# A change to a kernel

A Trainium2 kernel in raw Bass. Each change is traced through the code before it is run; then its result is given, and at the end why.

## The inputs

From the reference program:

~~~python
D_MODEL = 1024
BATCH = 1
SEQ = 256
DEPTH = 2
CTX_LEN = 256
GRID_W = 64
Q_BLOCK = 128
ROPE_THETA = 10000.0
EPS = 1e-6
MLA_HEADS = 6
MLA_Q_RANK = 256
MLA_KV_RANK = 128
MLA_NOPE = 64
MLA_ROPE = 32
MLA_V = 64
MLA_WIDTH = MLA_HEADS * MLA_V
GQA_HEADS = 6
GQA_KV_HEADS = 2
GQA_HEAD_DIM = 64
GQA_WIDTH = GQA_HEADS * GQA_HEAD_DIM
CONV_CH = 256
CONV_K = 31
MIX_WIDTH = MLA_WIDTH + GQA_WIDTH + CONV_CH
L_MLA_KV = 0
L_MLA_KR = L_MLA_KV + MLA_KV_RANK
L_GQA_K = L_MLA_KR + MLA_ROPE
L_GQA_V = L_GQA_K + GQA_KV_HEADS * GQA_HEAD_DIM
KV_COLS = L_GQA_V + GQA_KV_HEADS * GQA_HEAD_DIM
OFF_MLA_Q = 0
OFF_KV = OFF_MLA_Q + MLA_Q_RANK
OFF_GQA_Q = OFF_KV + KV_COLS
OFF_CONV = OFF_GQA_Q + GQA_WIDTH
OFF_GATE = OFF_CONV + 2 * CONV_CH
IN_COLS = OFF_GATE + MIX_WIDTH
N_MIXERS = 3
DA_HEADS = 8
DA_HEAD_DIM = 64
DA_V_DIM = 2 * DA_HEAD_DIM
ROPE_F = DA_HEAD_DIM // 4
FN_GROUPS = 8
FN_GROUP_DIM = D_MODEL // FN_GROUPS
HY_ORDER = 2
HY_EMB = 33
HY_BANDS = (HY_EMB - 1) // 2
def setup_inputs(seed=0):
    out = dict(first_inputs(seed))
    for name, value in second_inputs(seed + 1).items():
        if name != "x":
            out[name + "_2"] = value
    return out
def setup_inputs(seed=0):
    import zlib
    import numpy as np
    out = dict(_drawn_inputs(seed))
    spreads = {}
    factors = {'ctx': 3.001,
     'norm_w': 5.288,
     'b_mod': 4.539,
     'mla_q_norm': 7.526,
     'mla_kv_norm': 8.0,
     'gqa_q_norm': 8.0,
     'gqa_k_norm': 8.0,
     'conv_dw_b': 8.0,
     'conv_ln_w': 8.0,
     'conv_ln_b': 8.0,
     'conv_pw_b': 8.0,
     'norm1_g_2': 8.0,
     'norm2_g_2': 3.69,
     'attn_lq1_2': 5.543,
     'attn_lk1_2': 8.0,
     'attn_subln_g_2': 8.0,
     'fnet_b_o_2': 7.095,
     'final_g_2': 2.839}
    for name, (base, spread) in spreads.items():
        noise = np.random.default_rng([zlib.crc32(name.encode()), seed]).standard_normal(out[name].shape)
        drawn = base * np.exp(spread * noise) if base else spread * noise
        out[name] = __import__('jax').numpy.asarray(drawn.astype(out[name].dtype))
    for name, factor in factors.items():
        out[name] = (out[name] * factor).astype(out[name].dtype)
    return out
~~~

## The kernel

This version passes the check below. Parts that the changes do not touch are left out, as marked.

~~~python
from contextlib import ExitStack
import math
import numpy as np
import concourse.bass as bass
from concourse import mybir
F32 = mybir.dt.float32
F32R = mybir.dt.float32r
I32 = mybir.dt.int32
U32 = mybir.dt.uint32
ALU = mybir.AluOpType
ACT = mybir.ActivationFunctionType
AX_X = mybir.AxisListType.X
P = 128
D = 1024
KT = D // P
LAT = 256
# ... lines 17 to 31 left out
EXPERTS = 8
SLOTS = 96
GROUPS = SLOTS // 32
OVER = 5
# ... lines 36 to 38 left out
RING = 4
FRONT_RING = 3
MOE_RING = 8
# ... lines 42 to 52 left out
FILL = [[(0, 2), (1, 0), (1, 1)], [(1, 2), (2, 0), (2, 1)], [(2, 4), (2, 5), (3, 0), (3, 1), (3, 2)]]
NORM_FILL = {2: [(2, 2)], 3: [(2, 3)], 4: [(3, 3)], 5: [(3, 4)], 6: [(3, 5)]}
# ... lines 55 to 108 left out
def weight_chunks(a):
    def cols(w, c0, c1):
        return [(w[:, c0:c1].rearrange("(k p) n -> p k n", p=P), c1 - c0, 0)]
    def mods(parts):
        out = []
        for m, part in parts:
            w = (a["w_mod"][0], a["w_mod"][1], a["ada_w_2"][0], a["ada_w_2"][1])[m]
            out += [(f"mod{m}.{c}", cols(w, 512 * c, 512 * c + 512)) for c in (2 * part, 2 * part + 1)]
        return out
# ... lines 118 to 127 left out
    qkv = [(f"qkv{c}", cols(a["attn_w_qkv_2"][0], 512 * c, 512 * c + 512)) for c in range(6)]
    wo = [(f"wo{c}", cols(a["attn_w_o_2"][0], 512 * c, 512 * c + 512)) for c in range(2)]
    ff = []
    for c in range(FF_CHUNKS):
        ff.append((f"w1.{c}", cols(a["ff_w1_2"][0], 512 * c, 512 * c + 512)))
        ff.append((f"w3.{c}", cols(a["ff_w3_2"][0], 512 * c, 512 * c + 512)))
# ... lines 134 to 140 stand in the diff
    chunks = weight_chunks(a)
    index = {}
    for i, (name, _) in enumerate(chunks):
        index.setdefault(name, []).append(i)
# ... lines 145 to 151 stand in the diff
    used_last[FRONT_RING] = front
    for i in range(front, len(chunks)):
        slots.append(min(used_last, key=used_last.get))
        used_last[slots[i]] = use_rank(i)
    landed_at, earlier, total, loads = [], [], [0] * RING, [0] * RING
    for i, (_, parts) in enumerate(chunks):
        earlier.append(loads[slots[i]])
        loads[slots[i]] += 1
        total[slots[i]] += 16 * len(parts)
        landed_at.append(total[slots[i]])
    moe_slots = list(range(RING, LATE_SLOT)) + sorted(used_last, key=used_last.get) + [LATE_SLOT]
    with ExitStack() as ctx:
        def sb(name, shape, dt=F32):
            return ctx.enter_context(nc.sbuf_tensor(name, shape, dt))
        def sem(name):
            return ctx.enter_context(nc.semaphore(name))
        S_SCRATCH = 21400
        with ExitStack() as under:
            ring, H, modrow, scratch = [under.enter_context(nc.sbuf_tensor(name, shape, F32)) for name, shape in (
                ("ring", [P, RING * SLOT]), ("H", [P, KT, TOK]), ("modrow", [P, 2, 512]), ("scratch", [P, S_SCRATCH]))]
            X = under.enter_context(nc.sbuf_tensor("X", [P, KT, TOK], F32))
        ring_r, H_r, modrow_r, scratch_r = [sb(name, shape, F32R) for name, shape in (
            ("ring_r", [P, RING * SLOT]), ("H_r", [P, KT * TOK]), ("modrow_r", [P, KT, P]), ("scratch_r", [P, S_SCRATCH]))]
# ... lines 175 to 217 left out
        UP = view(14848, 2, 2, ROW)
# ... lines 219 to 245 left out
        FF_SUM = sb("ff_sum", [P, 3, LAT])
# ... lines 247 to 254 left out
        M0 = (MOE_RING - RING) * SLOT
        H2T = view(M0, 2, D)
        HIDDEN_T = [view(M0 + 2048 + 1536 * i, GROUPS, (4, 3)[i] * P) for i in range(2)]
        ROUTED = view(M0 + 2048, 512)
        flat = "p k t -> p (k t)"
        SIL = H[:, :, :].rearrange(flat)[:, 0:1536].rearrange("p (n c) -> p n c", n=GROUPS)
        HIDDEN = H[:, :, :].rearrange(flat)[:, 1536:3072].rearrange("p (n c) -> p n c", n=GROUPS)
        QUARTER = H[:, :, :].rearrange(flat)[:, 3072:3328]
        HE = modrow[:, :, :].rearrange("p a n -> p (a n)")[:, 0:KT * SLOTS].rearrange("p (k s) -> p k s", k=KT)
        slot_gate = sb("slot_gate", [P, 1])
        slot_next = sb("slot_next", [P, 2])
        slot_row = sb("slot_row", [P, 1], I32)
        result_row = sb("result_row", [P, 1], I32)
        PICK = sb("pick", [P, 2, SLOTS])
        OF_SLOT = sb("of_slot", [P, 2, 3])
        RESULT = H2T[:, 1, :]
        result_rows = nc.dram_tensor("result_rows", (1 + 2 * LAT, D), F32).ap()
# ... lines 272 to 277 stand in the diff
        R0 = M0 + 2048 + 1536 + 1152
        LG = view(R0, 2, 8)
        MX = view(R0 + 16, 2, 8)
# ... lines 281 to 292 left out
        SELR = view(R0 + 170, OVER)
        LISTF = view(R0 + 176, 32)
        OF_EXPERT = sb("of_expert", [P, 2, EXPERTS, 2])
# ... lines 296 to 302 stand in the diff
        rot = tab[:, T_ROT:T_ROT + P]
        rot32 = tab[64:96, T_ROT32:T_ROT32 + 32]
        cos, sin = tab[:, T_COS:T_COS + LAT], tab[:, T_SIN:T_SIN + LAT]
# ... lines 306 to 308 left out
        silu_bank = sem("silu_bank")
        silu_done = sem("silu_done")
        mult_bank = sem("mult_bank")
        mult_done = sem("mult_done")
        turned = sem("turned")
        tokens_ready = sem("tokens_ready")
        tokens_taken = sem("tokens_taken")
        select_ready = sem("select_ready")
        select_taken = sem("select_taken")
        gate_set = sem("gate_set")
        down_taken = sem("down_taken")
        quarter_ready = sem("quarter_ready")
        rows_turned = sem("rows_turned")
        weights_landed = [sem(f"weights_landed{s}") for s in range(MOE_RING)]
        weights_used = [sem(f"weights_used{s}") for s in range(MOE_RING)]
# ... lines 324 to 345 left out
        rope_ready = sem("rope_ready")
# ... lines 347 to 367 left out
        pick_ready = sem("pick_ready")
# ... lines 369 to 375 left out
        slot_rows_ready = sem("slot_rows_ready")
# ... lines 377 to 380 left out
        result_stored = sem("result_stored")
        gate_row_stored = sem("gate_row_stored")
        wide_landed = sem("wide_landed")
        chosen_landed = [sem(f"chosen_landed{tt}") for tt in range(2)]
        sum_ready = sem("sum_ready")
# ... lines 386 to 391 stand in the diff
            return TOK if l == 0 else LAT
        def streams(n):
            return [(s, s * LAT, (s + 1) * LAT) for s in range(n // LAT)]
        def attention_steps(units, fill, rope=0):
            sent = 0
            for s in range(units + 3):
# ... lines 398 to 412 left out
                if due:
                    yield "mod first", fill[sent]
# ... lines 415 to 443 left out
        WIDE = (512, 384)
# ... lines 445 to 482 left out
        HALVES1 += [(f"qkv{c}", 0, 256 * half, 256 * half + 256) for c in range(4) for half in range(2)]
        HALVES1 += [(f"qkv{c}", 0, None, half) for c in (4, 5) for half in range(2)]
        OUT1, LAYER1, QKV1 = 11, 15, 30
        WO1 = len(HALVES1)
        HALVES1 += [(f"wo{c}", 0, 256 * half, 256 * half + 256) for c in range(2) for half in range(2)]
# ... lines 488 to 502 left out
            return ring_r[:, o:o + rows * width].rearrange("p (k n) -> p k n", k=rows)
        SPLIT_BEFORE = SPLIT1 + len(FF_HALVES)
        assert len(moe_order()) == 3 * MOE_RING
# ... lines 506 to 511 stand in the diff
        def row(v):
            return v.rearrange("(a d) -> a d", a=1)
        small_loads = [(rows[r:r + src.shape[0], :], src) for r, src in (
# ... lines 515 to 517 left out
            (R_BMOD, a["b_mod"].rearrange("l (r d) -> (l r) d", d=D)),
            (R_ADA, a["ada_b_2"].rearrange("l (r d) -> (l r) d", d=D)))]
        small_loads += [(srows[r:r + src.shape[0], :], src) for r, src in (
# ... lines 521 to 536 left out
        def _(sp):
            sp.dma_start(xin[:, 0:2, :], a["x"][0].rearrange("(t p) d -> p t d", p=P)).then_inc(x_landed, 16)
            sp.dma_start(xin[:, 2:4, :], a["ctx"][0].rearrange("(t p) d -> p t d", p=P)).then_inc(x_landed, 16)
            for i, (_, parts) in enumerate(chunks):
                s = slots[i]
                if earlier[i]:
                    sp.wait_ge(weights_used[s], earlier[i])
                if s == FRONT_RING and earlier[i] == 1:
                    sp.wait_ge(hi_used, WO1)
                if i == len(FIRST) * 2 + 1:
                    sp.dma_start(tab[:, T_FRONT:T_ALL], table[:, T_FRONT:T_ALL]).then_inc(table_rest_landed, 16)
                    for dst, src in late_loads:
                        sp.dma_start(dst, src).then_inc(late_landed, 16)
                for src, width, off in parts:
                    k = src.shape[1]
                    dst = ring[:, s * SLOT + off:s * SLOT + off + k * width].rearrange("p (k n) -> p k n", k=k)
                    sp.dma_start(dst, src).then_inc(weights_landed[s], 16)
            def pass_loads(e, it):
                for c, (kind, st, q) in enumerate(moe_order()):
                    s = moe_slots[c % MOE_RING]
                    sp.wait_ge(weights_used[s], it * 3 + (used_base[s] + c // MOE_RING))
                    sp.dma_start(moe_slot(s, kind, st), moe_source(kind, e, st, q)).then_inc(weights_landed[s], 16)
            with sp.Fori(0, EXPERTS) as e:
                pass_loads(e, e)
            sp.wait_ge(list_ready, 1)
            extra = sp.value_load(LIST[0:1, L_EXTRA:L_EXTRA + 1], min_val=0, max_val=OVER)
            with sp.If(extra > 0):
                with sp.Fori(0, extra) as r:
                    expert = sp.value_load(LIST[0:1, bass.ds(r + EXPERTS, 1)], min_val=0, max_val=EXPERTS - 1)
# ... lines 566 to 569 left out
        def _(pool):
            for dst, src in small_loads[1::2]:
                pool.dma_start(dst, src).then_inc(vectors2_landed, 16)
            nc.gpsimd.memset(UP_FLAT, 0.0).then_inc(zeros_set, 1)
            pool.wait_ge(zeros_set, 1)
            pool.dma_start(token_rows[0:1, :], UP_FLAT[0:1, 0:D]).then_inc(zero_row_stored, 16)
            pool.dma_start(result_rows[0:1, :], UP_FLAT[0:1, 0:D]).then_inc(result_stored, 16)
# ... lines 577 to 582 stand in the diff
            with nc.allow_non_contiguous_dma(reason="one column of 1024 gates becomes a row"):
                pool.dma_start(gate_row.rearrange("o (k p) -> p (o k)", p=P), mod[3][:, 5 * KT:6 * KT, 0])                    .then_inc(gate_row_stored, 16)
            pool.wait_ge(gate_row_stored, 16)
            for wide, row_ in ((GATE_WIDE, gate_row), (FINAL_WIDE, a["final_g_2"].rearrange("(o n) -> o n", o=1))):
# ... lines 587 to 606 stand in the diff
                    r = 1 + LAT * choice + P * tt
                    pool.dma_start(CHOSEN[:, tt, choice, :], result_rows[r:r + P, :]).then_inc(chosen_landed[tt], 16)
        @block.tensor
        def _(pe):
# ... lines 611 to 614 left out
            def product(out_, w, x_, first, last):
                m = nc.tensor.matmul(out_, w, x_, start=first, stop=last)
                if release and not last:
                    m.then_inc(release.pop(0), 1)
                return m
            def split_product(bk, w, both, x_hi, first, last):
                product(bk[:, :].rearrange("p (a n) -> p a n", a=2), w[0], both, first, False)
                return product(bk[:, LAT:2 * LAT], w[1], x_hi, False, last)
# ... lines 623 to 627 left out
            def group(parts, out_of, paced=None):
                b, _ = start()
                for i, (w, x_) in enumerate(parts):
                    if paced is not None:
                        pe.wait_ge(h_ready, paced + i + 1)
                    m = product(out_of(bank[b]), w, x_, i == 0, i == len(parts) - 1)
# ... lines 634 to 646 left out
            def mod_half(mp, half):
                m, part = mp
# ... lines 649 to 773 left out
            def layer1(l):
# ... lines 775 to 805 left out
                scaled = [((g_scale + i) % 8, (g_scale + i) // 8 + 1) for i in range(6)]
# ... lines 807 to 811 left out
                for i in range(1, 6):
                    pe.wait_ge(bank_taken[scaled[i][0]], scaled[i][1])
# ... lines 814 to 825 left out
                pe.wait_ge(bank_taken[scaled[0][0]], scaled[0][1])
# ... lines 827 to 838 left out
                pe.wait_ge(rope_ready, 8 * l + 5)
                score_turns, copy_turns = {}, {}
                for what, u in attention_steps((24, 12)[l], FILL[l], 3):
# ... lines 842 to 853 left out
                    if what == "scores" and u == (12, 6)[l]:
                        pe.wait_ge(rope_ready, 8 * (l + 1))
# ... lines 856 to 980 left out
            pe.wait_ge(rope_ready, 16 + 2 * DA_HEADS)
# ... lines 982 to 1116 left out
            def gather_half(half):
                for k in range(4):
                    for tt in range(2):
                        f = P * (4 * half + k)
                        last = product(bank[5 + half][:, SLOTS * k:SLOTS * k + SLOTS], H2T[:, tt, f:f + P],
                                       PICK[:, tt, :], tt == 0, tt == 1)
                last.then_inc(tokens_ready, 1)
            def select(b):
                for tt in range(2):
                    last = product(bank[b][0:SLOTS, 0:3], PICK[:, tt, :], OF_SLOT[:, tt, :], tt == 0, tt == 1)
                last.then_inc(select_ready, 1)
# ... lines 1128 to 1131 left out
            pe.sem_inc(rows_turned, 1)
            pe.wait_ge(pick_ready, 1)
# ... lines 1134 to 1141 left out
            for c, column in ((0, T_PART), (OVER, T_LIMIT)):
                nc.tensor.matmul(bank[b][0:1, c:c + OVER], tab[0:2 * EXPERTS, column:column + 1],
                                 SELR[0:2 * EXPERTS, :], start=True, stop=True)
            nc.tensor.matmul(bank[b][0:1, 2 * OVER:2 * OVER + 1], tab[0:2 * EXPERTS, T_ONES:T_ONES + 1],
                             OVR[0:2 * EXPERTS, :], start=True, stop=True).then_inc(bank_ready[b], 1)
            for g in range(t.g - 8, t.g):
# ... lines 1148 to 1154 stand in the diff
                    assert what == (kind, st, q), (what, kind, st, q)
                    s, turn = moe_slots[c % MOE_RING], c // MOE_RING
                    pe.wait_ge(weights_landed[s], j * 48 + (landed_base[s] + 16 * (turn + 1)))
                    return s, moe_slot(s, kind, st)
                def tiles(dst, own, other, w, column, last_column, first, last):
                    for g in range(GROUPS):
                        product(dst[32 * g:32 * g + 32, :], own(g), w[:, column:column + dst.shape[-1]], first, last)
                    return product(dst[P - 32:P, :], other, w[:, last_column:last_column + dst.shape[-1]], first, last)
                def up(b0, kind, st, taken, ready, before=lambda r: None, after=lambda q: None):
                    n = WIDE[st]
                    for q in range(4):
                        s, w = moe_chunk(kind, st, q)
                        for r in range(GROUPS):
                            if q == 0:
                                before(r)
                                pe.wait_ge(taken, j * 6 + (3 * st + r + 1))
                            for kl in range(2):
                                k = 2 * q + kl
                                strips = w[:, kl, :].rearrange("p (c s i) -> p s c i", s=4, i=32)
                                for strip in range(4):
                                    m = product(bank[b0 + r][32 * strip:32 * strip + 32, 0:n],
# ... lines 1176 to 1178 left out
                        if q < 3:
                            m.then_inc(weights_used[s], 1)
                        else:
                            release.append(weights_used[s])
                        after(q)
                def turn_tokens():
                    pe.wait_ge(tokens_landed, j * 16 + 16)
                    for half in range(2):
                        pe.wait_ge(silu_done, j * 6 + (7 + half))
                        for k in range(4):
                            f = P * (4 * half + k)
                            last = nc.tensor.transpose(bank[half][:, SLOTS * k:SLOTS * k + SLOTS],
                                                       GATHERED[0:SLOTS, f:f + P], ident[0:SLOTS, 0:SLOTS])
                        last.then_inc(tokens_ready, 1)
                def down(st, q):
                    s, w = moe_chunk("w2", st, q)
                    rows = (4, 3)[st]
                    hidden = HIDDEN_T[st]
                    if q == 0:
                        pe.wait_ge(turned, j * 6 + (3 * st + 6))
                    for i in range(rows):
                        first, last = (st, q, i) == (0, 0, 0), (st, q, i) == (1, 3, rows - 1)
                        def part(g):
                            return hidden[:, g, 32 * (rows * q + i):32 * (rows * q + i) + 32]
                        for r in range(GROUPS):
                            dst = bank[6 + r // 2][:, LAT * (r % 2):LAT * (r % 2) + LAT]
# ... lines 1205 to 1210 stand in the diff
                        pe.wait_ge(pick_ready, 2)
                        select(7)
                up(0, "w1", 0, silu_done, silu_bank, after=first_select if first else lambda q: None)
                pe.wait_ge(pick_ready, j + 3)
                pe.wait_ge(mult_done, j * 6 + 3)
                pe.wait_ge(select_taken, j + 1)
                select(5)
                up(3, "w3", 0, mult_done, mult_bank,
                   lambda r: pe.wait_ge(select_taken, j + 2) if r == GROUPS - 1 else None)
                up(0, "w1", 1, silu_done, silu_bank)
                pe.wait_ge(down_taken, j * 3 + 3)
                down(0, 0)
                down(0, 1)
                up(3, "w3", 1, mult_done, mult_bank)
                down(0, 2)
# ... lines 1226 to 1240 stand in the diff
        def _(act):
            t = Turns()
            chained = [0]
            counts = {"scaled": 0}
            def link(ins):
                chained[0] += 1
                ins.then_inc(act_chain, 1)
                act.wait_ge(act_chain, chained[0])
            act.dma_start(tab[:, 0:T_FRONT], table[:, 0:T_FRONT]).then_inc(table_landed, 16)
            for dst, src in small_loads[::2]:
                act.dma_start(dst, src).then_inc(vectors_landed, 16)
            def take(func, dst, src, b, n, **kw):
                act.wait_ge(bank_ready[b], n + 1)
                nc.scalar.activation(dst, src, func, **kw).then_inc(bank_taken[b], 1)
            def mix_high(k, t0, t1, b, n):
                act.wait_ge(bank_taken[b], n + 1)
                nc.scalar.activation(H_HI[:, k, t0:t1], GATE[:, k, t0:t1], ACT.Copy).then_inc(mix_hi, 1)
            def copy_and_square(dst, dsq, src, b, n):
                act.wait_ge(bank_ready[b], n + 1)
                nc.scalar.activation(dst, src, ACT.Copy)
                nc.scalar.activation(dsq, src, ACT.Square).then_inc(bank_taken[b], 1)
            def mod_step(what, mc):
                b, n = t.next()
                if what == "mod first":
                    take(ACT.Copy, modrow[:, 0, :], bank[b][:, :], b, n)
# ... lines 1266 to 1280 left out
            def norm(i, written, ahead=lambda k: None, after_seed=lambda: None, between=lambda: None):
# ... lines 1282 to 1293 left out
                if i in (1, 3):
                    for s, t0, t1 in streams(n_tok):
                        for k in range(KT):
                            if s == 0 or k < KT - 1:
                                counts["scaled"] += 1
                                act.wait_ge(scaled_ready, counts["scaled"])
# ... lines 1300 to 1306 left out
                for k in range(KT):
                    if k < KT - 1:
                        counts["scaled"] += 1
                        act.wait_ge(scaled_ready, counts["scaled"])
# ... lines 1311 to 1323 left out
            def split1(n):
# ... lines 1325 to 1329 left out
                else:
                    act.wait_ge(weights_used[FRONT_RING], 1)
                nc.scalar.activation(high1(n), raw1(n, ring), ACT.Copy).then_inc(hi_ready, 1)
            def ff_split(n):
# ... lines 1334 to 1337 left out
                nc.scalar.activation(ff_high(n), ff_half(n, ring), ACT.Copy).then_inc(hi_ready, 1)
            def hidden_high(pair):
                if pair >= 0:
                    for i in range(2 * pair, 2 * pair + 2):
                        nc.scalar.activation(HID_HI[:, i, :], HID[:, i, :], ACT.Copy).then_inc(hidden_hi_ready, 1)
            def layer1(l):
                nq = queries(l)
                first = LAYER1 * l
# ... lines 1346 to 1408 left out
                act.wait_ge(rope_ready, 8 * l + 1)
# ... lines 1410 to 1450 left out
            for s in range(2):
                nc.scalar.activation(cond[:, s, :, 2:4], vec[:, :, R_C + 2 * s:R_C + 2 * s + 2],
                                     ACT.Silu).then_inc(cond_ready, 1)
# ... lines 1454 to 1538 left out
            for n, (name, half) in enumerate(FF_HALVES[:FF_OWN]):
                if name.startswith("w1"):
                    ups_ = [t.next(), t.next()]
                    for j, (b, bn) in enumerate(ups_):
# ... lines 1543 to 1545 left out
                        nc.scalar.activation(FF_SUM[:, j, :], bank[b][:, 0:LAT], ACT.Copy).then_inc(part_ready, 1)
                    for j, (b, bn) in enumerate(ups_):
# ... lines 1548 to 1550 left out
                        nc.scalar.activation(SI2[:, j, :], FF_SUM[:, j, :], ACT.Silu).then_inc(silu_ready, 1)
                    hidden_high(n // 2 - 1)
                elif name.startswith("w3"):
                    used = [t.next(), t.next()]
                    for j, (b, bn) in enumerate(used):
                        act.wait_ge(bank_ready[b], bn + 1)
                        nc.scalar.activation(HID[:, n - 1 + j, :], bank[b][:, 0:LAT], ACT.Copy).then_inc(part_ready, 1)
# ... lines 1558 to 1569 left out
            for g in range(KT):
                b, n = t.next()
                take(ACT.Copy, FG[:, g, :, :, 0:UNIQUE],
                     bank[b][:, 0:4 * UNIQUE].rearrange("p (t a c) -> p t a c", t=2, a=2), b, n)
            def mixed_high(g, b, n):
                act.wait_ge(bank_taken[b], n + 1)
                nc.scalar.activation(HN_HI[:, g, :], FF_SUM[:, g % 3, :], ACT.Copy).then_inc(mixed_hi_ready, 1)
            folded = []
            for g in range(KT):
# ... lines 1579 to 1581 left out
                nc.scalar.activation(EVEN[:, g % 2, 0:FOLD], bank[b][:, 0:FOLD], ACT.Copy).then_inc(even_ready, 1)
# ... lines 1583 to 1589 left out
            take(ACT.Copy, ROUTED[:, 0:LAT], bank[b][:, 0:LAT], b, n)
            t.skip(2)
            for i in range(4):
                b, n = t.next()
                take(ACT.Copy, H2T[:, i // 2, 512 * (i % 2):512 * (i % 2) + 512], bank[b][:, :], b, n)
            for i in range(4):
                b, n = t.next()
                take(ACT.Copy, X_ROWS[:, 2 * i:2 * i + 2, :], bank[b][:, :].rearrange("p (a c) -> p a c", a=2), b, n)
# ... lines 1598 to 1600 left out
            def tokens(b0, turn):
                for half in range(2):
                    act.wait_ge(tokens_ready, turn + half)
                    nc.scalar.activation(HE[:, 4 * half:4 * half + 4, :],
                                         bank[b0 + half][:, 0:4 * SLOTS].rearrange("p (k s) -> p k s", k=4),
# ... lines 1606 to 1629 stand in the diff
                nc.scalar.activation(root[:, 1, tt:tt + 1], root[:, 0, tt:tt + 1], ACT.Abs_reciprocal_sqrt,
                                     scale=1.0 / D, bias=tab[:, T_EPS:T_EPS + 1]).then_inc(seed_ready, 1)
            for tt in range(2):
                act.wait_ge(final_root, tt + 1)
                nc.scalar.activation(OUT[:, tt, 0:512], CHOSEN[:, tt, 1, 0:512], ACT.Identity,
# ... lines 1635 to 1641 left out
        def _(dve):
# ... lines 1643 to 1647 left out
            def link(ins):
                chained[0] += 1
                ins.then_inc(dve_chain, 1)
                dve.wait_ge(dve_chain, chained[0])
# ... lines 1652 to 1657 left out
            def bcast(x_, shape, axis):
                return x_.unsqueeze(axis).broadcast_to(shape)
            def mod_step(what, mc):
                if what == "mod first":
                    t.skip(1)
                    return
                m, part = mc
# ... lines 1665 to 1675 left out
            def roots(columns):
# ... lines 1677 to 1681 left out
                v.scalar_tensor_tensor(p_, bank[b][:, 0:columns], EPS, p_, ALU.add, ALU.mult).then_inc(bank_taken[b], 1)
                written(b, n)
                v.scalar_tensor_tensor(r, p_, 1.5, y, ALU.add, ALU.mult).then_inc(root_ready, 1)
            def add_squares(i, k):
# ... lines 1686 to 1689 left out
                total = v.tensor_tensor(squares(i)[:, k, 0:n_tok], squares(i)[:, k, 0:n_tok],
# ... lines 1691 to 1693 left out
                else:
                    total.then_inc(sums_ready, 1)
            def norm(i, x_written):
# ... lines 1697 to 1709 left out
                if i == 6:
                    dve.sem_inc(weights_used[LATE_SLOT], 1)
# ... lines 1712 to 1738 left out
                def low_h(k):
                    dve.wait_ge(h_hi_ready, counts["h hi"] + k + 1)
                    v.scalar_tensor_tensor(HN_LO[:, k, :], H[:, k, 0:LAT], mod[m][:, 3 * KT + k, 0:1],
                                           HN_HI[:, k, :].bitcast(F32), ALU.add, ALU.subtract).then_inc(h_ready, 1)
# ... lines 1743 to 1812 left out
            def rotate(x_, rotated, c_, s_, tmp_, b):
                if counts["rope"]:
                    dve.wait_ge(rope_ready, counts["rope"])
# ... lines 1816 to 1824 left out
            def layer1(l, x_written):
                nq = queries(l)
                ns = nq // LAT
                first = LAYER1 * l
# ... lines 1829 to 1840 left out
                def tap(j):
                    c, i = j // CONV_K, j % CONV_K
                    dst = CONV[:, c, 0:nq].rearrange("p (s t) -> p s t", s=ns)
                    src = UP[:, c, 0:ns, i:i + LAT]
# ... lines 1845 to 1896 left out
                rotate(KR[64:96, 0:LAT], bank[b][64:96, 0:LAT], cos32, sin32, ROTS[64:96, 0:LAT], b)\
                    .then_inc(rope_ready, 1)
# ... lines 1899 to 1901 left out
                v.tensor_copy(KG[64:128, 1, :], KG[0:64, 0, :]).then_inc(rope_ready, 1)
                for j in range(3):
                    b, n = ready()
                    rotate(QG[:, j, 0:LAT], bank[b][:, 0:LAT], cos, sin, ROTS[:, 0:LAT], b).then_inc(rope_ready, 1)
                for c in range(2):
                    b, n = ready()
                    written(*gate)
                    v.scalar_tensor_tensor(GATE[:, 6 + c, 0:nq], bank[b][:, 0:nq],
                                           svec[:, S_PWB + 2 * l + c:S_PWB + 2 * l + c + 1], GATE[:, 6 + c, 0:nq],
                                           ALU.add, ALU.mult).then_inc(bank_taken[b], 1)
# ... lines 1912 to 1918 left out
                for what, u in attention_steps((24, 12)[l], FILL[l], 3):
# ... lines 1920 to 1922 left out
                    if what == "rope":
                        b, n = ready()
                        rotate(QM[64:96, 2 * u:2 * u + 2, 0:LAT], bank[b][64:96, :].rearrange("p (h q) -> p h q", h=2),
                               bcast(cos32, r32, 1), bcast(sin32, r32, 1),
                               CONV[64:96, 0, :].rearrange("p (h q) -> p h q", h=2), b).then_inc(rope_ready, 1)
# ... lines 1928 to 1998 left out
            def rotations(dst, first, number):
                for h in range(first, first + number):
                    b, n = ready()
                    rotate(dst[:, h, 0:LAT], bank[b][:, 0:LAT], cos, sin, ROTS2[:, 0:LAT], b).then_inc(rope_ready, 1)
# ... lines 2003 to 2032 left out
            for what, u in attention_steps(2 * DA_HEADS, FILL[2]):
# ... lines 2034 to 2038 left out
                elif what == "scale":
# ... lines 2040 to 2045 left out
                    v.scalar_tensor_tensor(PR2[:, s, 0, :], PR2[:, s, 0, :], rinv[:, s, 0:1], PR2[:, s, 1, :],
                                           ALU.mult, ALU.add).then_inc(prob_ready, 1)
# ... lines 2048 to 2092 left out
            for s in range(RING, LATE_SLOT):
                dve.sem_inc(weights_used[s], 1)
# ... lines 2095 to 2140 left out
            v.tensor_tensor(MASK[:, :, 0:EXPERTS], OH1, OH2, ALU.add).then_inc(mask_ready, 1)
            dve.wait_ge(mask_ready, 1)
            link(v.tensor_scalar(NMSK, MASK[:, :, 0:EXPERTS], -FAR, FAR, ALU.mult, ALU.add))
            for tt in range(2):
                b, n = ready()
                last = v.tensor_tensor(POSM[:, tt, :], bank[b][:, 0:EXPERTS], NMSK[:, tt, :], ALU.add)
                last.then_inc(bank_taken[b], 1)
                written(b, n)
            for tt in range(2):
                last = v.tensor_scalar(PICK[:, tt, :], iota[:, 0:SLOTS], POSM[:, tt, 0:1], None, ALU.is_equal)
            last.then_inc(pick_ready, 1)
# ... lines 2152 to 2155 left out
            link(v.tensor_scalar(G2, EXD, 1.0, None, ALU.add))
            link(v.reciprocal(G1, G2))
            link(v.tensor_tensor(G2, EXD, G1, ALU.mult))
            for tt in range(2):
                last = v.tensor_scalar(GW[:, tt, :], OH1[:, tt, :], G1[:, tt:tt + 1], None, ALU.mult)
            link(last)
            for tt in range(2):
                last = v.scalar_tensor_tensor(GW[:, tt, :], OH2[:, tt, :], G2[:, tt:tt + 1], GW[:, tt, :],
                                              ALU.mult, ALU.add)
            for tt in range(2):
                last = v.tensor_scalar(RESULT_ROWS[:, tt, :], OH2[:, tt, :], float(LAT),
                                       tab[:, T_ROW + tt:T_ROW + tt + 1], ALU.mult, ALU.add)
            v.tensor_copy(OF_SLOT[:, :, 2], tab[:, T_ROW:T_ROW + 2])
            link(last)
            v.tensor_copy(OF_SLOT[:, :, 0:2], OF_EXPERT[:, :, 0, :]).then_inc(pick_ready, 1)
# ... lines 2171 to 2173 left out
            v.tensor_scalar(SELR[0:2 * EXPERTS, :], iota[0:2 * EXPERTS, 0:OVER], RNK[0:2 * EXPERTS, :],
                            OVR[0:2 * EXPERTS, :], ALU.is_equal, ALU.mult).then_inc(sel_ready, 1)
            link(v.memset(LISTF[0:1, :], 0.0))
            v.tensor_copy(LISTF[0:1, 0:EXPERTS], iota[0:1, 0:EXPERTS])
# ... lines 2178 to 2185 stand in the diff
            v.tensor_copy(LIST[:, :], LISTF[0:1, :]).then_inc(list_ready, 1)
            dve.wait_ge(select_ready, 1)
# ... lines 2188 to 2198 stand in the diff
                off = dve.value_load(LIST[0:1, bass.ds(j + (L_OFFSET + 1), 1)], min_val=0, max_val=2 * SLOTS)
                for tt in range(2):
                    v.tensor_scalar(PICK[:, tt, :], tab[:, bass.ds(off + T_IOTA, SLOTS)], POSM[:, tt, bass.ds(e, 1)], None,
# ... lines 2202 to 2237 stand in the diff
                mean, y, p_, r = (root[:, i, tt:tt + 1] for i in range(4))
                link(v.scalar_tensor_tensor(p_, y, -0.5 / D, y, ALU.mult, ALU.mult))
                link(v.scalar_tensor_tensor(p_, mean, D * EPS, p_, ALU.add, ALU.mult))
                v.scalar_tensor_tensor(r, p_, 1.5, y, ALU.add, ALU.mult).then_inc(final_root, 1)
                dve.wait_ge(final_root, tt + 1)
                v.tensor_scalar(OUT[:, tt, 512:D], CHOSEN[:, tt, 1, 512:D], r, None, ALU.mult)\
# ... lines 2244 to 2252 left out
def kernel(**inputs):
# ... lines 2254 to 2263 left out
    out = nc.dram_tensor("out_0", (1, LAT, D), F32, kind="ExternalOutput").ap()
    build(nc, aps, table, out)
    r = run(nc, [arrays], core_ids=[0])
    return r.results[0]["out_0"]
~~~

## The check

Each version is built for the chip and then run in the instruction-level simulator with its race detector on. The run must end, and the outputs must be finite and agree with the reference within bounds. A version can fail by a data race, a semaphore race, a deadlock, NaN or inf, wrong values, a read of memory that it has not written, or a refusal by the build. The simulator fills memory that was never written with NaN and refuses most reads of bytes that still belong to an earlier tile.

## Change 1, to the kernel above

~~~diff
--- before.py
+++ after.py
@@ -134,7 +134,7 @@
     ff += [(f"w2.{m}", cols(a["ff_w2_2"][0], P * m, P * m + P)) for m in range(KT)]
     fo = [(f"fo{c}", cols(a["fnet_w_o_2"][0], 512 * c, 512 * c + 512)) for c in range(2)]
     return (mods(FIRST) + inner0 + mods(FILL[0]) + out0 + inner1 + mods(FILL[1]) + out1
-            + mods(NORM_FILL[2]) + mods(NORM_FILL[3]) + qkv + mods(FILL[2][:4]) + wo + mods(FILL[2][4:])
+            + mods(NORM_FILL[2]) + mods(NORM_FILL[3]) + qkv + mods(FILL[2]) + wo
             + mods(NORM_FILL[4]) + ff
             + fo[:1] + mods(NORM_FILL[5]) + fo[1:] + mods(NORM_FILL[6]))
 def build(nc, a, table, out, dumps=None):
@@ -145,7 +145,7 @@
     front = index["qkv5"][0] + 1
     def use_rank(i):
         name = chunks[i][0]
-        behind = FILL[2][-1] if name.startswith("wo") else NORM_FILL[5][-1] if name == "fo0" else None
+        behind = NORM_FILL[5][-1] if name == "fo0" else None
         return i if behind is None else index[f"mod{behind[0]}.{2 * behind[1] + 1}"][0] + 0.5 + i / 1000
     slots = list(range(RING)) + [(i - RING) % FRONT_RING for i in range(RING, front)]
     used_last = {slots[i]: i for i in range(front)}
@@ -272,6 +272,8 @@
         X_ROWS = X[:, :, LAT:TOK]
         GATE_WIDE, FINAL_WIDE = X[:, 0:4, 0:LAT], X[:, 4:8, 0:LAT]
         CHOSEN = view(4096, 2, 2, D)
+        CHOSEN_SLOT = RING + 1
+        PICK_ROWS = FF_SUM[:, 0, :]
         GATHERED = H2T[:, 0, :]
         gate_row = nc.dram_tensor("gate_row", (1, D), F32).ap()
         token_rows = nc.dram_tensor("token_rows", (1 + LAT, D), F32).ap()
@@ -296,7 +298,7 @@
         GW, RESULT_ROWS = OF_EXPERT[:, :, :, 0], OF_EXPERT[:, :, :, 1]
         IXU = sb("IXU", [P, 2, 8], U32)
         LIST = sb("LIST", [1, 32], I32)
-        L_PASSES, L_EXTRA, L_OFFSET = 14, 15, 16
+        L_EXTRA, L_OFFSET = 15, 16
         bank = [ctx.enter_context(nc.psum_tensor(f"bank{b}", [P, 512], F32)) for b in range(8)]
         ident = tab[:, T_ID:T_ID + P]
         ones = tab[:, T_ONES:T_ONES + P]
@@ -386,6 +388,10 @@
         final_root = sem("final_root")
         final_ready = sem("final_ready")
         final_rest_ready = sem("final_rest_ready")
+        rows_zeroed = sem("rows_zeroed")
+        picks_turned = sem("picks_turned")
+        picks_ready = sem("picks_ready")
+        combined = sem("combined")
         stored = sem("stored")
         block = ctx.enter_context(nc.Block())
         def queries(l):
@@ -506,6 +512,7 @@
         LAST_SLOT = moe_slots[(len(moe_order()) - 1) % MOE_RING]
         used_base = loads + [1] * (MOE_RING - RING)
         landed_base = total + [0] * (MOE_RING - RING)
+        COMBINED = (4, 5, 2, 3)
         def pass_done(j):
             return weights_used[LAST_SLOT], j * 3 + (used_base[LAST_SLOT] + 3)
         OUT = view(0, 2, D)
@@ -577,6 +584,10 @@
             pool.wait_ge(zero_row_stored, 16)
             pool.wait_ge(result_stored, 16)
             nc.gpsimd.memset(UP_FLAT, 0.0).then_inc(pads_clear, 1)
+            pool.wait_ge(rope_ready, 1)
+            for i in range(2 * LAT // P):
+                pool.dma_start(result_rows[1 + P * i:1 + P * i + P, :], token_rows[0:1, :].broadcast_to([P, D]))\
+                    .then_inc(rows_zeroed, 16)
             pool.wait_ge(rows_turned, 1)
             for tt in range(2):
                 pool.dma_start(token_rows[1 + P * tt:1 + P * tt + P, :], H2T[:, tt, :]).then_inc(rows_stored, 16)
@@ -587,20 +598,26 @@
                 pool.dma_start(wide, row_.broadcast_to([P, D]).rearrange("p (a c) -> p a c", c=LAT)).then_inc(wide_landed, 16)
             pool.wait_ge(rows_stored, 32)
             pool.wait_ge(list_ready, 1)
-            passes = pool.value_load(LIST[0:1, L_PASSES:L_PASSES + 1], min_val=EXPERTS, max_val=EXPERTS + OVER)
-            with pool.Fori(0, passes) as j:
+            extra = pool.value_load(LIST[0:1, L_EXTRA:L_EXTRA + 1], min_val=0, max_val=OVER)
+            end = extra + (EXPERTS - 1)
+            pool.wait_ge(rows_zeroed, 16 * (2 * LAT // P))
+            def gather_tokens(j):
                 pool.wait_ge(slot_rows_ready, j + 1)
                 pool.sem_inc(row_turn, 1)
                 pool.indirect_dma_start(GATHERED[0:SLOTS, :], None, token_rows[:, :],
                                         bass.IndirectOffsetOnAxis(ap=slot_row[0:SLOTS, 0:1], axis=0))\
                     .then_inc(tokens_landed, 16)
+            with pool.Fori(0, end) as j:
+                gather_tokens(j)
                 pool.wait_ge(down_taken, j * 3 + 6)
                 pool.sem_inc(row_turn, 1)
                 pool.indirect_dma_start(result_rows[:, :],
                                         bass.IndirectOffsetOnAxis(ap=result_row[0:SLOTS, 0:1], axis=0),
                                         RESULT[0:SLOTS, :], None)\
                     .then_inc(result_stored, 16)
-            pool.wait_ge(result_stored, passes * 16 + 16)
+            gather_tokens(end)
+            pool.wait_ge(result_stored, end * 16 + 16)
+            pool.wait_ge(weights_used[CHOSEN_SLOT], end * 3 + (used_base[CHOSEN_SLOT] + 3))
             pool.sem_inc(row_turn, 1)
             for tt in range(2):
                 for choice in range(2):
@@ -1148,7 +1165,7 @@
                 pe.wait_ge(bank_taken[g % 8], g // 8 + 1)
             for primed in (silu_done, turned, down_taken):
                 pe.sem_inc(primed, 3)
-            def expert_pass(j, first=False):
+            def expert_pass(j, first=False, may_end=False):
                 order = iter(enumerate(moe_order()))
                 def moe_chunk(kind, st, q):
                     c, what = next(order)
@@ -1205,6 +1222,18 @@
                             m = tiles(dst, part, part(r), w[:, i, :], LAT * r, LAT * GROUPS, first and r != 1,
                                       last and r != 0)
                     m.then_inc(weights_used[s], 1)
+                def turn_picks():
+                    for tt in range(2):
+                        last = nc.tensor.transpose(bank[2][0:SLOTS, P * tt:P * tt + P], PICK[:, tt, :], ident)
+                    last.then_inc(picks_turned, 1)
+                def combine():
+                    pe.wait_ge(picks_ready, j + 1)
+                    for half in range(2):
+                        pe.wait_ge(down_taken, j * 3 + (4 + 2 * half))
+                        for tt in range(2):
+                            product(bank[COMBINED[2 * half + tt]][:, :],
+                                    PICK_ROWS[0:SLOTS, P * tt:P * tt + P], RESULT[0:SLOTS, 512 * half:512 * half + 512],
+                                    True, True).then_inc(combined, 1)
                 pe.wait_ge(tokens_taken, j * 2 + 2)
                 def first_select(q):
                     if q == 0:
@@ -1226,15 +1255,19 @@
                 down(0, 3)
                 turn_tokens()
                 for q in range(4):
+                    if q == 3 and may_end:
+                        turn_picks()
                     down(1, q)
                 assert not release
+                if may_end:
+                    combine()
             for e in range(EXPERTS):
-                expert_pass(e, e == 0)
+                expert_pass(e, e == 0, e == EXPERTS - 1)
             pe.wait_ge(list_ready, 1)
             extra = pe.value_load(LIST[0:1, L_EXTRA:L_EXTRA + 1], min_val=0, max_val=OVER)
             with pe.If(extra > 0):
                 with pe.Fori(0, extra) as r:
-                    expert_pass(r + EXPERTS)
+                    expert_pass(r + EXPERTS, may_end=True)
                 pe.nop()
             turn_log["pe"] = t.g
         @block.scalar
@@ -1606,24 +1639,34 @@
                                          ACT.Copy).then_inc(tokens_taken, 1)
             tokens(5, 1)
             act.wait_ge(list_ready, 1)
-            passes = act.value_load(LIST[0:1, L_PASSES:L_PASSES + 1], min_val=EXPERTS, max_val=EXPERTS + OVER)
-            with act.Fori(0, passes) as j:
-                def silu(st):
-                    for r in range(GROUPS):
-                        act.wait_ge(silu_bank, j * 6 + (3 * st + r + 1))
-                        act.wait_ge(mult_done, j * 6 + (3 * st + r + 1))
-                        nc.scalar.activation(SIL[:, r, 0:WIDE[st]], bank[r][:, 0:WIDE[st]], ACT.Silu)\
-                            .then_inc(silu_done, 1)
-                silu(0)
-                silu(1)
-                tokens(0, j * 2 + 3)
+            extra = act.value_load(LIST[0:1, L_EXTRA:L_EXTRA + 1], min_val=0, max_val=OVER)
+            end = extra + (EXPERTS - 1)
+            def silu(j, st):
+                for r in range(GROUPS):
+                    act.wait_ge(silu_bank, j * 6 + (3 * st + r + 1))
+                    act.wait_ge(mult_done, j * 6 + (3 * st + r + 1))
+                    nc.scalar.activation(SIL[:, r, 0:WIDE[st]], bank[r][:, 0:WIDE[st]], ACT.Silu)\
+                        .then_inc(silu_done, 1)
+            def quarters(j):
                 act.wait_ge(*pass_done(j))
                 for r in range(GROUPS):
                     nc.scalar.activation(QUARTER[32 * r:32 * r + 32, :],
                                          bank[6 + r // 2][P - 32:P, LAT * (r % 2):LAT * (r % 2) + LAT],
                                          ACT.Copy).then_inc(quarter_ready, 1)
+            with act.Fori(0, end) as j:
+                silu(j, 0)
+                silu(j, 1)
+                tokens(0, j * 2 + 3)
+                act.sem_inc(picks_ready, 1)
+                quarters(j)
+            silu(end, 0)
+            silu(end, 1)
+            tokens(0, end * 2 + 3)
+            act.wait_ge(picks_turned, extra + 1)
+            nc.scalar.activation(PICK_ROWS[0:SLOTS, :], bank[2][0:SLOTS, 0:2 * P], ACT.Copy).then_inc(picks_ready, 1)
+            quarters(end)
             for tt in range(2):
-                act.wait_ge(sum_ready, tt + 1)
+                act.wait_ge(sum_ready, 3 + tt)
                 nc.scalar.activation(OUT[:, tt, :], CHOSEN[:, tt, 0, :], ACT.Square, accum_out=root[:, 0, tt:tt + 1])\
                     .then_inc(squares_ready, 1)
                 act.wait_ge(squares_ready, KT * 7 + tt + 1)
@@ -2178,8 +2221,6 @@
             b, n = ready()
             v.tensor_copy(LISTF[0:1, EXPERTS:EXPERTS + OVER], bank[b][0:1, 0:OVER])
             v.tensor_copy(LISTF[0:1, L_OFFSET + EXPERTS:L_OFFSET + EXPERTS + OVER], bank[b][0:1, OVER:2 * OVER])
-            v.tensor_scalar(LISTF[0:1, L_PASSES:L_PASSES + 1], bank[b][0:1, 2 * OVER:2 * OVER + 1], float(EXPERTS), None,
-                            ALU.add)
             v.tensor_copy(LISTF[0:1, L_EXTRA:L_EXTRA + 1], bank[b][0:1, 2 * OVER:2 * OVER + 1])\
                 .then_inc(bank_taken[b], 1)
             written(b, n)
@@ -2188,11 +2229,40 @@
             v.tensor_copy(slot_next[0:SLOTS, :], bank[7][0:SLOTS, 0:2]).then_inc(select_taken, 1)
             dve.sem_inc(mult_done, 3)
             dve.wait_ge(list_ready, 1)
-            passes = dve.value_load(LIST[0:1, L_PASSES:L_PASSES + 1], min_val=EXPERTS, max_val=EXPERTS + OVER)
-            with dve.Fori(0, passes) as j:
+            extra = dve.value_load(LIST[0:1, L_EXTRA:L_EXTRA + 1], min_val=0, max_val=OVER)
+            end = extra + (EXPERTS - 1)
+            def set_gate(j):
                 dve.wait_ge(select_taken, j + 1)
                 dve.wait_ge(down_taken, j * 3 + 3)
                 v.tensor_copy(slot_gate[0:SLOTS, :], slot_next[0:SLOTS, 0:1]).then_inc(gate_set, 1)
+            def select_next(j):
+                dve.wait_ge(select_ready, j + 2)
+                v.tensor_copy(slot_row[0:SLOTS, :], bank[5][0:SLOTS, 2:3]).then_inc(slot_rows_ready, 1)
+                v.tensor_copy(slot_next[0:SLOTS, :], bank[5][0:SLOTS, 0:2]).then_inc(select_taken, 1)
+            def multiply(j):
+                for st in range(2):
+                    for r in range(GROUPS):
+                        dve.wait_ge(mult_bank, j * 6 + (3 * st + r + 1))
+                        dve.wait_ge(silu_done, j * 6 + (3 * st + r + 4))
+                        dve.wait_ge(turned, j * 6 + (3 * st + r + 1))
+                        v.tensor_tensor(HIDDEN[:, r, 0:WIDE[st]], SIL[:, r, 0:WIDE[st]], bank[3 + r][:, 0:WIDE[st]],
+                                        ALU.mult).then_inc(mult_done, 1)
+                        dve.wait_ge(mult_done, j * 6 + (3 * st + r + 4))
+                        v.transpose(HIDDEN_T[st][:, r, :], HIDDEN[:, r, 0:WIDE[st]]).then_inc(turned, 1)
+            def result(c, n, src):
+                v.scalar_tensor_tensor(RESULT[0:SLOTS, LAT * c:LAT * (c + n)].rearrange("p (a c) -> p a c", a=n),
+                                       src.rearrange("p (a c) -> p a c", a=n), slot_gate[0:SLOTS, 0:1],
+                                       GATE_WIDE[0:SLOTS, c:c + n, :], ALU.mult, ALU.mult).then_inc(down_taken, 1)
+            def results(j):
+                dve.wait_ge(gate_set, j + 1)
+                dve.wait_ge(*pass_done(j))
+                dve.wait_ge(wide_landed, 32)
+                result(0, 2, bank[6][0:SLOTS, :])
+                result(2, 1, bank[7][0:SLOTS, 0:LAT])
+                dve.wait_ge(quarter_ready, j * 3 + 3)
+                result(3, 1, QUARTER[0:SLOTS, :])
+            with dve.Fori(0, end) as j:
+                set_gate(j)
                 dve.wait_ge(result_stored, j * 16 + 16)
                 v.tensor_copy(result_row[0:SLOTS, :], slot_next[0:SLOTS, 1:2])
                 e = dve.value_load(LIST[0:1, bass.ds(j + 1, 1)], min_val=0, max_val=EXPERTS - 1)
@@ -2202,36 +2272,31 @@
                                     ALU.is_equal)
                 v.tensor_copy(OF_SLOT[:, :, 0:2], OF_EXPERT[:, :, bass.ds(e, 1), :].rearrange("p t e c -> p t (e c)"))\
                     .then_inc(pick_ready, 1)
-                dve.wait_ge(select_ready, j + 2)
-                v.tensor_copy(slot_row[0:SLOTS, :], bank[5][0:SLOTS, 2:3]).then_inc(slot_rows_ready, 1)
-                v.tensor_copy(slot_next[0:SLOTS, :], bank[5][0:SLOTS, 0:2]).then_inc(select_taken, 1)
-                for st in range(2):
-                    for r in range(GROUPS):
-                        dve.wait_ge(mult_bank, j * 6 + (3 * st + r + 1))
-                        dve.wait_ge(silu_done, j * 6 + (3 * st + r + 4))
-                        dve.wait_ge(turned, j * 6 + (3 * st + r + 1))
-                        v.tensor_tensor(HIDDEN[:, r, 0:WIDE[st]], SIL[:, r, 0:WIDE[st]], bank[3 + r][:, 0:WIDE[st]],
-                                        ALU.mult).then_inc(mult_done, 1)
-                        dve.wait_ge(mult_done, j * 6 + (3 * st + r + 4))
-                        v.transpose(HIDDEN_T[st][:, r, :], HIDDEN[:, r, 0:WIDE[st]]).then_inc(turned, 1)
-                def result(c, n, src):
-                    v.scalar_tensor_tensor(RESULT[0:SLOTS, LAT * c:LAT * (c + n)].rearrange("p (a c) -> p a c", a=n),
-                                           src.rearrange("p (a c) -> p a c", a=n), slot_gate[0:SLOTS, 0:1],
-                                           GATE_WIDE[0:SLOTS, c:c + n, :], ALU.mult, ALU.mult).then_inc(down_taken, 1)
-                dve.wait_ge(gate_set, j + 1)
-                dve.wait_ge(*pass_done(j))
-                dve.wait_ge(wide_landed, 32)
-                result(0, 2, bank[6][0:SLOTS, :])
-                result(2, 1, bank[7][0:SLOTS, 0:LAT])
-                dve.wait_ge(quarter_ready, j * 3 + 3)
-                result(3, 1, QUARTER[0:SLOTS, :])
+                select_next(j)
+                multiply(j)
+                results(j)
+            set_gate(end)
+            dve.wait_ge(gate_set, end + 1)
+            dve.sem_inc(pick_ready, 1)
+            select_next(end)
+            multiply(end)
             wide = "p (a c) -> p a c"
             for tt in range(2):
+                total, other = (CHOSEN[:, tt, i, :].rearrange(wide, a=4) for i in range(2))
+                dve.wait_ge(chosen_landed[tt], 32)
+                link(v.tensor_tensor(total, total, other, ALU.add))
+                link(v.tensor_tensor(total, total, X_ROWS[:, 4 * tt:4 * tt + 4, :], ALU.add))
+            dve.wait_ge(result_stored, end * 16 + 16)
+            results(end)
+            for half in range(2):
+                for tt in range(2):
+                    part = CHOSEN[:, tt, 0, 512 * half:512 * half + 512]
+                    i = 2 * half + tt
+                    dve.wait_ge(combined, extra * 4 + (i + 1))
+                    v.tensor_tensor(part, part, bank[COMBINED[i]][:, :], ALU.add).then_inc(sum_ready, 1)
+            for tt in range(2):
                 total, scaled = (CHOSEN[:, tt, i, :].rearrange(wide, a=4) for i in range(2))
-                dve.wait_ge(chosen_landed[tt], 32)
-                link(v.tensor_tensor(total, total, scaled, ALU.add))
-                v.tensor_tensor(total, total, X_ROWS[:, 4 * tt:4 * tt + 4, :], ALU.add).then_inc(sum_ready, 1)
-                dve.wait_ge(sum_ready, tt + 1)
+                dve.wait_ge(sum_ready, 3 + tt)
                 v.tensor_tensor(scaled, total, FINAL_WIDE, ALU.mult).then_inc(moe_added, 1)
             for tt in range(2):
                 dve.wait_ge(seed_ready, counts["roots"] + tt + 1)
~~~

### Trace

1. The diff in order.
   - Weight order: all of `FILL[2]` (five entries, ten chunks) precedes `wo`, and `use_rank` drops its `wo` case.
   - Names: `CHOSEN_SLOT` = 5, `PICK_ROWS` = `FF_SUM[:, 0, :]`, `COMBINED` = (4, 5, 2, 3), four semaphores. `L_PASSES` goes.
   - Pool: four DMAs zero `result_rows`; the loop runs `end = extra + 7` trips, then one gather without a scatter, then the `CHOSEN` loads.
   - PE: `turn_picks` (bank 2) and `combine` (banks 4, 5, 2, 3) in passes that may be last.
   - ACT: the last pass is peeled, with a copy of bank 2 into `PICK_ROWS`.
   - DVE: the last pass is peeled, the `CHOSEN` sums move before the last results, and four PSUM adds are new.

2. Can the weight order lock? Let f be the first chunk after the front. The slots holding ranks f-3, f-2, f-1 take f, f+1, f+2; call them A, B, C. The tie at rank f goes to A for f+3, since slot 3 is last in the dict. Then slot 3 takes f+4, B f+5, C f+6, A f+7, slot 3 f+8, B f+9, C `wo0`, A `wo1`. So `wo` waits for f+6 and f+7, the fill `(3, 1)`. Both load order and use order put `wo` after the fills. Slot 3 still first reloads at f+4, so `sp.wait_ge(hi_used, WO1)` falls on the same chunk as before. `total`, `loads` and `moe_slots` are recomputed. The lines where ACT splits `wo` are left out; a split placed before the fourth fill would be the only danger, and no printed line shows one.

3. Zeroing: `token_rows[0:1]` is waited for with `zero_row_stored, 16`. Four DMAs of 128 rows cover rows 1..512, each adding 16, and `wait_ge(rows_zeroed, 64)` precedes every scatter. `rope_ready, 1` comes from DVE in layer 0. Pool's prior obligations there, the `vectors2_landed` loads and `pads_clear`, are issued before the wait. No cycle appears.

4. Pass counts with extra = 0: end = 7.
   - Loop trips 0..6 give `pick_ready` 2 + 7 = 9 and the new `dve.sem_inc` makes 10; PE's last pass waits j + 3 = 10.
   - The sequencer increment cannot overtake the earlier engine increment: `select_next(6)` waited for `select_ready` 8, which PE reaches only after `pick_ready` 9.
   - `select_taken` is 1 + 7 = 8 for `set_gate(7)`, and 9 after `select_next(7)`, PE's j + 2.
   - `slot_rows_ready` reaches 8 for `gather_tokens(7)`, and `tokens_landed` reaches 128 = 7*16+16.
   - With extra = 2, end = 9 and the same sums hold.

5. Is `PICK` the last pass's pick when transposed? Trip end-1 writes it from `LIST[end]` and the peeled pass does not write it, so yes. In pass 7 with extra > 0 it holds pass 8's pick, but that copy is not used. Its overwriting in DVE trip 8 follows `results(7)`, which waited on `pass_done(7)`, an increment on a matmul after `turn_picks`. The Trainium skill's tensor page says matmuls complete in program order, so that read is closed.

6. Bank 2 at `turn_picks`: the last reader is `silu(.., 1)` for r = 2, count 9 + 6j. `down(1, 0)` waited `turned` j*6+9, and DVE raised that after waiting `silu_done` j*6+9. The transpose is [128, 96] with a 128 identity into [96, 128] at columns 0 and 128: legal, fp32 into PSUM. Its flags touch bank 2 only, so the open groups in banks 6 and 7 keep their bits.

7. `picks_ready`: ACT's sem_inc per loop trip gives end, the final copy gives end + 1. PE waits j + 1. For extra = 0 the eighth increment is the copy itself. For extra = 2, pass 7 takes the eighth from trip 7 and pass 9 takes the tenth from the copy. `picks_turned` reaches extra + 1 only in the last pass, so ACT's write to `PICK_ROWS` follows earlier combines. In a non-last combine `PICK_ROWS` holds old `FF_SUM` values, written over 128 partitions and 256 columns by the earlier stages; that result is overwritten.

8. `combine` waits on `down_taken`: it stands at 3 + 3j before the pass. The first result (columns 0..511) makes 4 + 3j, the wait for half 0. The third makes 6 + 3j, the wait for half 1. Banks 3 to 5 were last read by `multiply`, closed by `turned` 9; bank 5's select output is read before `select_taken` j + 2. Bank 2 is read before `picks_ready`. The output is [128 tokens, 512], K = 96, both operands F32, one full bank.

9. Is `CHOSEN` free when Pool fills it early? R0 = M0 + 4736 with `S_SCRATCH` 21400 fits SLOT = 4096 (an eight-row, 512-wide chunk), so slot 5 is scratch 4096..8191, exactly `CHOSEN`. Slot 5 serves chunks 1, 9 and 17. Chunk 17 is `w3` stage 1, q = 3; its release rides on the first product of `down(0, 2)`. Pool waits end*3 + 1 + 3, exactly the count after that release. SP loads no later pass into it.

10. Does DVE waiting for `chosen_landed` before `results(end)` lock? Pool needs `slot_rows_ready` (already raised), scatter end-1, and slot 5's release. The release needs `turned` from `multiply(end)`, which precedes the wait. PE then stops only in `combine`. ACT's copy needs `picks_turned`, issued before `down(1, 3)`; `quarters` follows. No cycle.

11. `results(end)` overwrites RESULT after `result_stored` end*16+16, so the last scatter has read it. `slot_gate` comes from the pass end-1 select, before `select_next(end)` rewrites `slot_next`, with `gate_set` waited.

12. Values: the last pass's rows in `result_rows` remain zero, and the picked matmul adds them once. Empty slots have all-zero picks and finite RESULT. `combined` is extra*4 + i + 1. `sum_ready` order is half 0 tt 0, half 0 tt 1, half 1 tt 0, half 1 tt 1, so 3 + tt covers both halves. Each add has one PSUM input, which the Trainium skill's PSUM page permits. `OUT` over slot 4 is written after these sums, hence after chunk 16.

13. For non-last combines, RESULT is rewritten only after `pass_done` of the following pass, later in PE order. Removing `L_PASSES` leaves `LISTF` 14 at its memset zero, and no printed reader remains.

14. Forecast: no fault is found. The riskiest access is the early DMA into `CHOSEN`, closed by `pool.wait_ge(weights_used[CHOSEN_SLOT], ...)`. The residue is the unseen `wo` split.

Verdict before the run: it passes the check (chance of passing: 83 in 100).

### Result

The version passed the check.

## Why change 1 passed

A near version failed with a data race:

~~~text
RaceCondition: Single-core race (core 0)
WRITE(slot_next) without proper synchronization with prior op READ(slot_next) which is DVE instruction #1429, but this WRITE is only synchronized with DVE instructions through #1428.
Prior Instruction I-18728 : DVE TensorCopy wait:S[down_taken]>=R[DVE_tmp_18725] out=[dt.float32@slot_gate_set:[[1, 96], [1, 1]]] in=[dt.float32@slot_next_set:[[2, 96], [1, 1]]]  update:S[gate_set]++1
Current Instruction I-18734 : DVE TensorCopy out=[dt.float32@slot_next_set:[[2, 96], [1, 2]]] in=[dt.float32@bank5_set:[[512, 96], [1, 2]]]  update:S[select_taken]++1
~~~

From that version to this one:

~~~diff
--- before.py
+++ after.py
@@ -299,5 +299,5 @@
         IXU = sb("IXU", [P, 2, 8], U32)
         LIST = sb("LIST", [1, 32], I32)
-        L_PASSES, L_EXTRA, L_OFFSET = 14, 15, 16
+        L_EXTRA, L_OFFSET = 15, 16
         bank = [ctx.enter_context(nc.psum_tensor(f"bank{b}", [P, 512], F32)) for b in range(8)]
         ident = tab[:, T_ID:T_ID + P]
@@ -2222,6 +2222,4 @@
             v.tensor_copy(LISTF[0:1, EXPERTS:EXPERTS + OVER], bank[b][0:1, 0:OVER])
             v.tensor_copy(LISTF[0:1, L_OFFSET + EXPERTS:L_OFFSET + EXPERTS + OVER], bank[b][0:1, OVER:2 * OVER])
-            v.tensor_scalar(LISTF[0:1, L_PASSES:L_PASSES + 1], bank[b][0:1, 2 * OVER:2 * OVER + 1], float(EXPERTS), None,
-                            ALU.add)
             v.tensor_copy(LISTF[0:1, L_EXTRA:L_EXTRA + 1], bank[b][0:1, 2 * OVER:2 * OVER + 1])\
                 .then_inc(bank_taken[b], 1)
@@ -2279,4 +2277,5 @@
                 results(j)
             set_gate(end)
+            dve.wait_ge(gate_set, end + 1)
             dve.sem_inc(pick_ready, 1)
             select_next(end)
~~~

The place most easily broken is `slot_next` in the peeled last pass. `set_gate(end)` reads it into `slot_gate`, and `select_next(end)` then rewrites it.

In the loop trips the read was ordered through `pick_ready`. The `OF_SLOT` copy, a DVE instruction after the read, raised it on completion; PE waited for it before `select(5)`, and DVE waited for `select_ready`. The old all-passes loop held the same way.

The peeled pass has no such copy: `dve.sem_inc(pick_ready, 1)` raises the count from the sequencer. The Trainium skill's PSUM page says sequencer instructions wait only for earlier ones to be dispatched, not completed. So `select_ready` no longer shows that the read ended.

The near version's message names that pair: I-18728 reads `slot_next` and updates `gate_set`, I-18734 writes it, and the write is synchronised only through #1428, one short of the read at #1429. The hunk that bears on this adds `dve.wait_ge(gate_set, end + 1)`. `set_gate` runs `end + 1` times, so that count means the last read has completed. The rule comes from the message and the skill page. The other counts also close, and the simulator run passed; no chip run is shown.

The trace in hindsight. The forecast was right. Step 11 decided it: it says `slot_gate` is taken "before `select_next(end)` rewrites `slot_next`, with `gate_set` waited". It did not say why that wait is needed: step 4 tested the sequencer `pick_ready` increment only against the earlier `pick_ready` increment, and step 14 ranked the `CHOSEN` load as riskiest. Step 2 leaned on the left-out `wo` split, and step 9 inferred SLOT = 4096 and the slot layout, whose own lines are not printed; the pass settles the `wo` doubt for the simulator.

To carry over. When a loop's last trip is peeled and an engine instruction's increment becomes a `sem_inc`, list every earlier read or write on that engine whose completion the old increment proved, and check that each is now covered by a wait or an explicit drain.
